# Residual stream x: DRAM copy kept in the output tensor and saved column by column at the end of the MLP

A Trainium2 kernel in raw Bass, reviewed for correctness before it was run.

## The reference

~~~python
import jax, jax.numpy as jnp
from jax import lax
import numpy as np
D_MODEL = 1024
BATCH = 1
SEQ = 1024
DEPTH = 2
HEAD_DIM = 64
N_RET_HEADS = 6
N_GM_HEADS = 4
N_FOX_HEADS = 6
D_RET = N_RET_HEADS * HEAD_DIM
D_GM = N_GM_HEADS * HEAD_DIM
D_FOX = N_FOX_HEADS * HEAD_DIM
D_MIX = D_RET + D_GM + D_FOX
CHUNK = 128
D_FF = 2816
CONV_W = 3
ROPE_BASE = 10000.0
EPS = 1e-6
NEG_INF = -1e30
SPLIT_SIZES = (D_RET, D_RET, D_RET, D_RET, D_GM, D_GM, D_FOX, D_FOX, D_FOX, N_FOX_HEADS)
D_IN = sum(SPLIT_SIZES)
kernel_name = "hybrid_retention_gmlp_fox_block"
def split_points():
    pts, acc = [], 0
    for s in SPLIT_SIZES[:-1]:
        acc += s
        pts.append(acc)
    return pts
def rms_norm(x, g):
    xf = x.astype(jnp.float32)
    y = xf * lax.rsqrt(jnp.mean(xf * xf, axis=-1, keepdims=True) + EPS)
    return (y * g.astype(jnp.float32)).astype(x.dtype)
def layer_norm(x, g, b):
    xf = x.astype(jnp.float32)
    mu = jnp.mean(xf, axis=-1, keepdims=True)
    var = jnp.mean(jnp.square(xf - mu), axis=-1, keepdims=True)
    return (xf - mu) * lax.rsqrt(var + EPS) * g.astype(jnp.float32) + b.astype(jnp.float32)
def rotary(x):
    S = x.shape[1]
    half = HEAD_DIM // 2
    inv = ROPE_BASE ** (-jnp.arange(half, dtype=jnp.float32) / half)
    ang = jnp.arange(S, dtype=jnp.float32)[:, None] * inv[None, :]
    cos = jnp.cos(ang)[None, :, None, :]
    sin = jnp.sin(ang)[None, :, None, :]
    x1, x2 = x[..., :half], x[..., half:]
    return jnp.concatenate([x1 * cos - x2 * sin, x1 * sin + x2 * cos], axis=-1)
def retention(q, k, v):
    B, S, H, D = q.shape
    N = S // CHUNK
    gamma = 1.0 - 2.0 ** (-5.0 - jnp.arange(H, dtype=jnp.float32))
    log_g = jnp.log(gamma)
    qc = q.reshape(B, N, CHUNK, H, D)
    kc = k.reshape(B, N, CHUNK, H, D)
    vc = v.reshape(B, N, CHUNK, H, D)
    idx = jnp.arange(CHUNK, dtype=jnp.float32)
    rel = idx[:, None] - idx[None, :]
    decay = jnp.where(rel[None] >= 0,
                      jnp.exp(log_g[:, None, None] * jnp.maximum(rel, 0.0)[None]), 0.0)
    scores = jnp.einsum('bnthd,bnshd->bnhts', qc, kc) * decay[None, None]
    y_inner = jnp.einsum('bnhts,bnshe->bnthe', scores, vc)
    k_dec = jnp.exp(log_g[None, :] * (CHUNK - 1 - idx)[:, None])
    kv = jnp.einsum('bnshd,bnshe->bnhde', kc * k_dec[None, None, :, :, None], vc)
    chunk_decay = jnp.exp(log_g * CHUNK)[None, :, None, None]
    def step(state, kv_n):
        return state * chunk_decay + kv_n, state
    init = jnp.zeros((B, H, D, D), jnp.float32)
    _, prev = lax.scan(step, init, jnp.moveaxis(kv, 1, 0))
    prev = jnp.moveaxis(prev, 0, 1)
    q_dec = jnp.exp(log_g[None, :] * (idx + 1.0)[:, None])
    y_cross = jnp.einsum('bnthd,bnhde->bnthe', qc * q_dec[None, None, :, :, None], prev)
    return (y_inner + y_cross).reshape(B, S, H, D)
def chunk_spatial_gate(u, v, w_s, b_s):
    B, S, G, D = v.shape
    N = S // CHUNK
    mask = jnp.tril(jnp.ones((CHUNK, CHUNK), dtype=bool))
    w = jnp.where(mask[None], w_s, 0.0)
    vc = v.reshape(B, N, CHUNK, G, D)
    mixed = jnp.einsum('gts,bnsgd->bntgd', w, vc) + b_s.T[None, None, :, :, None]
    return u * mixed.reshape(B, S, G, D)
def forgetting_attention(q, k, v, log_f):
    B, S, H, D = q.shape
    N = S // CHUNK
    scale = D ** -0.5
    cum = jnp.transpose(jnp.cumsum(log_f, axis=1), (0, 2, 1))
    kpos = jnp.arange(S)
    def block(i):
        start = i * CHUNK
        qs = lax.dynamic_slice_in_dim(q, start, CHUNK, axis=1)
        cq = lax.dynamic_slice_in_dim(cum, start, CHUNK, axis=2)
        logits = jnp.einsum('bthd,bshd->bhts', qs, k) * scale
        logits = logits + (cq[..., :, None] - cum[..., None, :])
        qpos = start + jnp.arange(CHUNK)
        mask = kpos[None, :] <= qpos[:, None]
        logits = jnp.where(mask[None, None], logits, NEG_INF)
        p = jax.nn.softmax(logits, axis=-1)
        return jnp.einsum('bhts,bshd->bthd', p, v)
    out = lax.map(block, jnp.arange(N))
    return jnp.moveaxis(out, 0, 1).reshape(B, S, H, D)
def causal_dwconv(h, w, b):
    C = h.shape[-1]
    y = lax.conv_general_dilated(h, w[:, None, :], window_strides=(1,),
                                 padding=((CONV_W - 1, 0),),
                                 dimension_numbers=('NWC', 'WIO', 'NWC'),
                                 feature_group_count=C)
    return y + b
def setup_inputs(seed: int = 0) -> dict:
    key = jax.random.key(seed)
    ks = jax.random.split(key, 20)
    L, D = DEPTH, D_MODEL
    def nrm(k, shape, s):
        return jax.random.normal(k, shape, jnp.float32) * s
    return {
        "x": nrm(ks[0], (BATCH, SEQ, D), 1.0),
        "c": nrm(ks[1], (BATCH, D), 1.0),
        "ada_w": nrm(ks[2], (L, D, 6 * D), 0.5 * D ** -0.5),
        "ada_b": nrm(ks[3], (L, 6 * D), 0.02),
        "norm1_g": 1.0 + nrm(ks[4], (L, D), 0.02),
        "w_in": nrm(ks[5], (L, D, D_IN), D ** -0.5),
        "ret_norm_g": 1.0 + nrm(ks[6], (L, N_RET_HEADS, HEAD_DIM), 0.02),
        "gm_ln_g": 1.0 + nrm(ks[7], (L, D_GM), 0.02),
        "gm_ln_b": nrm(ks[8], (L, D_GM), 0.02),
        "gm_ws": nrm(ks[9], (L, N_GM_HEADS, CHUNK, CHUNK), CHUNK ** -0.5),
        "gm_bs": 1.0 + nrm(ks[10], (L, N_GM_HEADS, CHUNK), 0.02),
        "fox_qn_g": 1.0 + nrm(ks[11], (L, HEAD_DIM), 0.02),
        "fox_kn_g": 1.0 + nrm(ks[12], (L, HEAD_DIM), 0.02),
        "fox_bf": jax.random.uniform(ks[13], (L, N_FOX_HEADS), jnp.float32, 2.0, 6.0),
        "w_o": nrm(ks[14], (L, D_MIX, D), D_MIX ** -0.5),
        "norm2_g": 1.0 + nrm(ks[15], (L, D), 0.02),
        "w_up": nrm(ks[16], (L, D, 2 * D_FF), D ** -0.5),
        "conv_w": nrm(ks[17], (L, CONV_W, 2 * D_FF), CONV_W ** -0.5),
        "conv_b": nrm(ks[18], (L, 2 * D_FF), 0.02),
        "w_down": nrm(ks[19], (L, D_FF, D), D_FF ** -0.5),
    }
def reference(x, c, ada_w, ada_b, norm1_g, w_in, ret_norm_g, gm_ln_g, gm_ln_b, gm_ws, gm_bs,
              fox_qn_g, fox_kn_g, fox_bf, w_o, norm2_g, w_up, conv_w, conv_b, w_down):
    B, S, _ = x.shape
    f32 = jnp.float32
    cond = jax.nn.silu(c)
    for l in range(DEPTH):
        mod = cond @ ada_w[l] + ada_b[l]
        sh1, sc1, gt1, sh2, sc2, gt2 = [m[:, None, :] for m in jnp.split(mod, 6, axis=-1)]
        h = rms_norm(x, norm1_g[l]) * (1.0 + sc1) + sh1
        proj = h @ w_in[l]
        q_r, k_r, v_r, g_r, u_g, v_g, q_f, k_f, v_f, f_f = jnp.split(proj, split_points(), axis=-1)
        qr = rotary(q_r.reshape(B, S, N_RET_HEADS, HEAD_DIM).astype(f32))
        kr = rotary(k_r.reshape(B, S, N_RET_HEADS, HEAD_DIM).astype(f32)) * (HEAD_DIM ** -0.5)
        vr = v_r.reshape(B, S, N_RET_HEADS, HEAD_DIM).astype(f32)
        y_r = rms_norm(retention(qr, kr, vr), ret_norm_g[l]).reshape(B, S, D_RET)
        y_r = y_r * jax.nn.silu(g_r.astype(f32))
        u = jax.nn.gelu(u_g.astype(f32))
        vg = layer_norm(jax.nn.gelu(v_g.astype(f32)), gm_ln_g[l], gm_ln_b[l])
        y_g = chunk_spatial_gate(u.reshape(B, S, N_GM_HEADS, HEAD_DIM),
                                 vg.reshape(B, S, N_GM_HEADS, HEAD_DIM),
                                 gm_ws[l].astype(f32), gm_bs[l].astype(f32)).reshape(B, S, D_GM)
        qf = rms_norm(q_f.reshape(B, S, N_FOX_HEADS, HEAD_DIM).astype(f32), fox_qn_g[l])
        kf = rms_norm(k_f.reshape(B, S, N_FOX_HEADS, HEAD_DIM).astype(f32), fox_kn_g[l])
        vf = v_f.reshape(B, S, N_FOX_HEADS, HEAD_DIM).astype(f32)
        log_f = jax.nn.log_sigmoid(f_f.astype(f32) + fox_bf[l].astype(f32))
        y_f = forgetting_attention(qf, kf, vf, log_f).reshape(B, S, D_FOX)
        mix = jnp.concatenate([y_r, y_g, y_f], axis=-1).astype(x.dtype)
        x = x + gt1 * (mix @ w_o[l])
        h2 = rms_norm(x, norm2_g[l]) * (1.0 + sc2) + sh2
        up = causal_dwconv(h2 @ w_up[l], conv_w[l], conv_b[l])
        a, bv = jnp.split(up, 2, axis=-1)
        x = x + gt2 * ((jax.nn.silu(a) * bv) @ w_down[l])
    return x
_drawn_inputs = setup_inputs
def setup_inputs(seed=0):
    import zlib
    import numpy as np
    out = dict(_drawn_inputs(seed))
    spreads = {}
    factors = {'norm1_g': 6.683,
     'ret_norm_g': 8.0,
     'gm_ln_g': 8.0,
     'gm_ln_b': 8.0,
     'gm_bs': 8.0,
     'fox_qn_g': 8.0,
     'fox_kn_g': 8.0,
     'norm2_g': 6.637,
     'conv_b': 7.145}
    for name, (base, spread) in spreads.items():
        noise = np.random.default_rng([zlib.crc32(name.encode()), seed]).standard_normal(out[name].shape)
        drawn = base * np.exp(spread * noise) if base else spread * noise
        out[name] = __import__('jax').numpy.asarray(drawn.astype(out[name].dtype))
    for name, factor in factors.items():
        out[name] = (out[name] * factor).astype(out[name].dtype)
    return out
~~~

## The kernel before

This version passed the check below.

Parts that the change does not touch are left out, as marked.

~~~python
from contextlib import ExitStack
import concourse.bass as bass
from concourse import mybir
import numpy as np
F32 = mybir.dt.float32
F32R = mybir.dt.float32r
BF16 = mybir.dt.bfloat16
ALU = mybir.AluOpType
ACT = mybir.ActivationFunctionType
AX = mybir.AxisListType
P = 128
D = 1024
S = 1024
L = 2
KT = D // P
TT = S // P
HALF = 512
DH = 64
PAIRS = 3
GH = 4
DG = GH * DH
FF = 2816
FT = FF // P
GROUPS = (6, 5)
EPS = 1e-6
MROW, CROW = 96, 64
C3 = 3 * P
CV = DG + 6
MASK = -1e30
MIX_EARLY = (0, 1, 3, 4, 5, 6)
MIX_ORDER = (*MIX_EARLY, 7, 2)
class Tally:
    ORDER = (("norm1", 1), ("gm", 1), ("pair", PAIRS - 1), ("last", 1), ("wo", 1), ("norm2", 1))
    ROUND = (("upF", 1), ("upA", GROUPS[0] - 1), ("dnA", KT // 2), ("upB", GROUPS[1]), ("dnB", KT // 2))
    def __init__(self, sem, unit=1, before=0, rounds=2, **per_trip):
        per_trip.setdefault("last", per_trip.get("pair", 0))
        per_trip.setdefault("upF", per_trip.get("upA", 0))
# ... lines 38 to 65 left out
def build(nc, t):
    ctx = ExitStack()
    with ctx:
# ... lines 69 to 82 left out
        WCOL = KT * C3
# ... lines 84 to 165 left out
        rv = at("rv", [P, TT, P], F32, e_at + 20480)
        rqT = at("rqT", [P, S], F32, e_at + 24576)
        rkT = at("rkT", [P, S], F32, e_at + 28672)
        sil = at("sil", [P, S], F32, e_at + 32768)
        qd = [at(f"qd{i}", [P, P], F32, e_at + 18432 + 512 * i) for i in range(2)]
        end = e_at + 36864
        fmix = at("fmix", [P, S], F32, end)
        sc = [at(f"sc{i}", [P, 2 * P], F32, o) for i, o in enumerate((e_at + 19456, end + 4096))]
        mrow = at("mrow", [16, P], F32, end + 4096)
        assert end + 5120 <= nc.sbuf_usable_end, (end + 5120, nc.sbuf_usable_end)
        condb = at("condb", [P, D], F32, e_at)
        adat = [at(f"adat{i}", [P, 4, D], F32, hhi_at + 16384 * i) for i in range(4)]
        condo = at("condo", [P, D], F32, g_at)
        adao = [at(f"adao{i}", [P, D], F32, o) for i, o in enumerate((g_at + 4096, *(e_at + 24576 + 4096 * i for i in range(3))))]
        condm = at("condm", [P, D], F32, wlo_at[1] + 8192)
        fhi = at("fhi", [P, P * KT], F32R, whi_at[0] + 8192)
        flo = at("flo", [P, P * KT], F32R, wlo_at[0] + 8192)
        fraw = at("fraw", [P, P * KT], F32, wlo_at[0] + 8192)
        ghi_at = 4 * (KT * C3 - KT * CV)
        gvhi = at("gvhi", [P, KT * CV], F32R, whi_at[0] + ghi_at)
        gvlo = at("gvlo", [P, KT * CV], F32R, wlo_at[0] + ghi_at)
        gvraw = at("gvraw", [P, KT * CV], F32, wlo_at[0] + ghi_at)
        adam = [at(f"adam{i}", [P, D], F32, wlo_at[i] + 4096) for i in range(2)]
        ps = ctx.enter_context(nc.psum_tensor("ps", [P, 8, HALF], F32))
        xs = nc.dram_tensor("xs", [KT, P, S], F32, kind="Internal").ap()
        mixd = nc.dram_tensor("mixd", [KT, P, S], F32, kind="Internal").ap()
        cumd = nc.dram_tensor("cumd", [6, S], F32, kind="Internal").ap()
        def sem(name):
            return ctx.enter_context(nc.semaphore(name))
        updn = dict(upF=0, upA=1, upB=1)
        dn = dict(upF=1, dnA=1, dnB=1)
        full = [Tally(sem(f"full{b}"), **n) for b, n in enumerate([
            dict(gm=5, pair=8, wo=4, **updn),
            dict(gm=5, pair=8),
            dict(gm=3, pair=22, wo=4, **updn),
            dict(gm=2, pair=11),
            dict(gm=3, pair=21, **dn),
            dict(gm=2, pair=9),
            dict(norm1=1, gm=2, pair=1, norm2=1, **dn),
            dict(gm=1)])]
        free = [Tally(sem(f"free{b}"), **n) for b, n in enumerate([
            dict(gm=5, pair=10, wo=4, **updn),
            dict(gm=5, pair=9),
            dict(gm=3, pair=22, wo=4, **updn),
            dict(gm=2, pair=11),
            dict(gm=3, pair=21, **dn),
            dict(gm=2, pair=9),
            dict(norm1=1, gm=2, pair=2, norm2=1, **dn),
            dict(gm=1, pair=1)])]
        blocks = dict(upA=1, dnA=1, upB=1, dnB=1)
        f_raw = Tally(sem("f_raw"), 16, upF=1)
        w_raw = [Tally(sem("w_raw0"), 16, pair=1, wo=2, upF=0, **blocks),
                 Tally(sem("w_raw1"), 16, gm=1, pair=1, wo=1, **blocks)]
        w_hi = [Tally(sem("w_hi0"), pair=4, wo=8, **blocks), Tally(sem("w_hi1"), gm=4, pair=4, wo=4, **blocks)]
        w_lo = [Tally(sem("w_lo0"), pair=4, wo=8, **blocks), Tally(sem("w_lo1"), gm=4, pair=4, wo=4, **blocks)]
        gv_raw = Tally(sem("gv_raw"), 16, before=1, norm2=1)
        gv_hi = Tally(sem("gv_hi"), before=4, norm2=4)
        gv_lo = Tally(sem("gv_lo"), before=4, norm2=4)
        wg_raw = Tally(sem("wg_raw"), 16, pair=1)
        wg_hi = Tally(sem("wg_hi"), pair=1)
        wg_lo = Tally(sem("wg_lo"), pair=1)
        sq_done = Tally(sem("sq_done"), before=8, rounds=1, wo=8, dnB=2)
        acc_step = Tally(sem("acc_step"), before=8, rounds=1, wo=8, dnB=2)
        rstd_done = Tally(sem("rstd_done"), norm1=1, norm2=1)
        h_full = Tally(sem("h_full"), norm1=8, norm2=8)
        h_hi = Tally(sem("h_hi"), norm1=8, norm2=8, wo=8)
        h_lo = Tally(sem("h_lo"), norm1=8, norm2=8, wo=8)
        c_first = sem("c_first")
        c_in = Tally(sem("c_in"), 16, wo=1, norm2=1)
        cond_done = Tally(sem("cond_done"), before=1, wo=1, norm2=1)
        ada_in = [Tally(sem(f"ada_in{i}"), 16, before=1, wo=8, dnA=int(i == 0), dnB=int(i == 1)) for i in range(4)]
        ada_dot = Tally(sem("ada_dot"), before=16, wo=32, dnA=1, dnB=1)
        dot_kept = Tally(sem("dot_kept"), dnA=1, dnB=1)
        mod_ready = Tally(sem("mod_ready"), norm1=2, wo=3)
        x_saved = Tally(sem("x_saved"), 16, norm1=8)
        x_back = Tally(sem("x_back"), 16, wo=8)
        par_in = Tally(sem("par_in"), 16, norm1=9)
        fg_scaled = Tally(sem("fg_scaled"), gm=1)
        prep = Tally(sem("prep"), norm1=9)
        v_gelu = Tally(sem("v_gelu"), gm=8)
        ln_step = Tally(sem("ln_step"), gm=26)
        ln_rs = Tally(sem("ln_rs"), gm=2)
        ws_mask = Tally(sem("ws_mask"), gm=1)
        mix_out = Tally(sem("mix_out"), 16, gm=2, pair=1, last=0)
        gate_v = Tally(sem("gate_v"), gm=3)
        gate_s = Tally(sem("gate_s"), gm=3)
        cum_out = Tally(sem("cum_out"), 16, gm=1)
        fq_in = Tally(sem("fq_in"), pair=8)
        rq_in = Tally(sem("rq_in"), pair=8)
        f_sq = Tally(sem("f_sq"), pair=1)
        f_ss = Tally(sem("f_ss"), pair=1)
        f_rs = Tally(sem("f_rs"), pair=2)
        f_norm = Tally(sem("f_norm"), pair=1)
        cum_in = Tally(sem("cum_in"), 16, pair=2)
        neg_max = Tally(sem("neg_max"), pair=1)
        m_in = Tally(sem("m_in"), 16, pair=2)
        pv_done = Tally(sem("pv_done"), pair=24)
        den_inv = Tally(sem("den_inv"), pair=4)
        f_out = Tally(sem("f_out"), 16, pair=1, last=0)
        rot_step = Tally(sem("rot_step"), pair=8)
        sc_second = Tally(sem("sc_second"), pair=8)
        qd_done = Tally(sem("qd_done"), pair=8)
        y_done = Tally(sem("y_done"), pair=8)
        r_sq = Tally(sem("r_sq"), pair=1)
        r_rs = Tally(sem("r_rs"), pair=1)
        r_mix = Tally(sem("r_mix"), pair=2)
        st_half = Tally(sem("st_half"), pair=7)
        mix_in = Tally(sem("mix_in"), 16, last=6)
        y_lin = Tally(sem("y_lin"), upA=2, upB=2)
        y_cv = Tally(sem("y_cv"), upA=2, upB=2)
        y_silu = Tally(sem("y_silu"), upA=1, upB=1)
        g_full = Tally(sem("g_full"), upA=1, upB=1)
        g_hi = Tally(sem("g_hi"), upA=1, upB=1)
        g_lo = Tally(sem("g_lo"), upA=1, upB=1)
        x_in = [sem(f"x_in{i}") for i in range(2)]
        const_in, once, mask_zero, mask_set, out_done = (
            sem(n) for n in ("const_in", "once", "mask_zero", "mask_set", "out_done"))
        NCONST = 12
        passed = {e: sem(f"passed_{e.name}") for e in (mybir.EngineType.Pool, mybir.EngineType.SP, mybir.EngineType.PE,
                                                       mybir.EngineType.DVE)}
        def start_at_one(eng, *tallies):
            for tally in tallies:
                eng.sem_inc(tally.sem, 1)
        def own(eng):
            eng.sem_inc(passed[eng.engine], 1)
        def banks(lead):
            return ps[:, lead:lead + 2, :].rearrange("p b c -> p (b c)")
        def chunk(buf, cols, k):
            return buf[:, 0:k * cols].rearrange("p (k c) -> p k c", k=k)
        def mlp_phases(eng, l, j, up, down, between=None):
            for n, (phase_up, phase_dn) in enumerate((("upA", "dnA"), ("upB", "dnB"))):
                g = GROUPS[n]
                if n == 0:
                    up((l, "upF", j, 0), n, 0, (l, "upA", j, 0))
                with eng.Fori(1 - n, g - 1) as i:
                    up((l, phase_up, j, i + (n - 1)), n, i, (l, phase_up, j, i + n))
                up((l, phase_up, j, g - 2 + n), n, g - 1, (l, phase_dn, j, 0))
                if between is not None and n == 1 and j == 1:
                    between(l)
                with eng.Fori(0, KT // 2 - 1) as o:
                    down((l, phase_dn, j, o), n, o, (l, phase_dn, j, o + 1))
                o = KT // 2 - 1
                down((l, phase_dn, j, o), n, o, (l, "upB", j, 0) if n == 0 else (l, "upF", 1, 0) if j == 0 else None)
        def block_of(regular, first, b, pos):
            return (first if pos[1] == "upF" and b == 0 else regular[b]), P
        def arrival(b, pos):
            return f_raw if pos[1] == "upF" and b == 0 else w_raw[b]
        block = ctx.enter_context(nc.Block())
        @block.sync
        def _(sp):
# ... lines 316 to 319 left out
            for k, name in enumerate(("ident", "ones", "bones", "cos", "sin", "decay", "qdec", "kdec", "cdec")):
                dst = dict(ident=ident, ones=ones, bones=bones, cos=cos, sin=sin, decay=decay, qdec=qdec,
                           kdec=kdec, cdec=cdec)[name]
                sp.dma_start(dst.ap(), t[name]).then_inc(const_in, 16)
            sp.dma_start(n1g.ap(), t["norm1_g"]).then_inc(const_in, 16)
            sp.dma_start(n2g.ap(), t["norm2_g"]).then_inc(const_in, 16)
            sp.dma_start(adab.ap(), t["ada_b"]).then_inc(const_in, 16)
            sp.dma_start(chunk(gvraw, CV, KT), t["w_gv_next"][L - 1]).then_inc(gv_raw.sem, 16)
            with sp.Fori(0, L) as l:
                n1 = (l, "norm1")
                sp.wait_ge(ada_dot.sem, ada_dot.at(n1))
                own(sp)
                sp.wait_ge(full[6].sem, full[6].at(n1))
                own(sp)
                sp.dma_start(chunk(wraw[1], DG, KT), t["w_gu"][l]).then_inc(w_raw[1].sem, 16)
# ... lines 335 to 397 left out
                            sp.wait_ge(full[2 * b].sem, full[2 * b].at(pos))
                            own(sp)
                            sp.wait_ge(full[4 + 2 * b].sem, full[4 + 2 * b].at(pos))
                            own(sp)
                            sp.dma_start(chunk(wraw[b], P, GROUPS[n]), t[("w_dnA", "w_dnB")[n]][l, j, 2 * o + b]).then_inc(w_raw[b].sem, 16)
                        sp.wait_ge(ada_dot.sem, ada_dot.at(pos))
                        own(sp)
                        sp.dma_start(adam[n].ap(), t["ada_next"][l, 8 * j + 4 * n + o]).then_inc(ada_in[n].sem, 16)
                        if n * j == 1 and following is None:
                            sp.dma_start(chunk(gvraw, CV, KT), t["w_gv_next"][l]).then_inc(gv_raw.sem, 16)
                    mlp_phases(sp, l, j, up, down)
        @block.gpsimd
        def _(pool):
            start_at_one(pool, prep, ws_mask)
            pool.memset(maskb.ap(), 0.0).then_inc(mask_zero, 1)
            pool.memset(maskT.ap(), 0.0).then_inc(mask_zero, 1)
            pool.wait_ge(ada_in[1].sem, 16)
            for i in range(2):
                pool.dma_start(x[:, 4 * i:4 * i + 4, :], t["x"][:, 4 * i:4 * i + 4, :]).then_inc(x_in[i], 16)
            pool.wait_ge(mask_zero, 2)
            pool.affine_select(out=maskb[:, S - P:S], in_=maskb[:, S - P:S], compare_op=ALU.is_ge, fill=MASK,
                               base=0, pattern=[[-1, P]], channel_multiplier=1).then_inc(mask_set, 1)
            pool.affine_select(out=maskT.ap(), in_=maskT.ap(), compare_op=ALU.is_ge, fill=MASK,
                               base=0, pattern=[[1, P]], channel_multiplier=-1).then_inc(mask_set, 1)
            with pool.Fori(0, L) as l:
                n1 = (l, "norm1")
                for i in range(2):
                    pool.wait_ge(x_in[i], 16)
                pool.wait_ge(free[4].sem, free[4].at(n1))
                pool.wait_ge(free[6].sem, free[6].at(n1))
                pool.wait_ge(h_lo.sem, h_lo.at(n1))
                own(pool)
                for k in range(KT):
                    pool.dma_start(xs[k], x[:, k, :]).then_inc(x_saved.sem, 16)
                pool.wait_ge(full[6].sem, full[6].at(n1, 1))
                own(pool)
                for dst, src in ((cw.ap(), t["conv_w"][l]), (cb.ap(), t["conv_b"][l]), (rg.ap(), t["ret_g"][l]),
                                 (fg.ap(), t["fox_g"][l]), (bfc.ap(), t["fox_bf"][l]), (wsT.ap(), t["gm_ws"][l]),
                                 (bsc.ap(), t["gm_bs"][l]),
                                 (lng.ap(), t["ln_g"][l].partition_broadcast(P)),
                                 (lnb.ap(), t["ln_b"][l].partition_broadcast(P))):
                    pool.dma_start(dst, src).then_inc(par_in.sem, 16)
                pool.wait_ge(x_saved.sem, x_saved.at(n1, 8))
                pool.wait_ge(h_lo.sem, h_lo.at(n1, 8))
                own(pool)
                for h in range(2):
                    pool.memset(qT[h][64:128, :], 0.0).then_inc(prep.sem, 1)
                    pool.memset(kT[h][64:128, :], 0.0).then_inc(prep.sem, 1)
                pool.wait_ge(prep.sem, prep.at(n1, 4))
                own(pool)
                pool.memset(vext[:, :, :, DH:P], 1.0).then_inc(prep.sem, 1)
                for h in range(2):
                    pool.wait_ge(prep.sem, prep.at(n1, 5 + 2 * h))
                    own(pool)
                    pool.memset(qT[h][CROW:CROW + 1, :], 1.0).then_inc(prep.sem, 1)
                    pool.wait_ge(prep.sem, prep.at(n1, 6 + 2 * h))
                    own(pool)
                    pool.memset(kT[h][MROW:MROW + 1, :], 1.0).then_inc(prep.sem, 1)
                pool.wait_ge(prep.sem, prep.at(n1, 9))
                own(pool)
                pool.wait_ge(par_in.sem, par_in.at(n1, 9))
                own(pool)
                gm = (l, "gm")
                pool.affine_select(out=wsT.ap(), in_=wsT.ap(), compare_op=ALU.is_ge, fill=0.0, base=0,
                                   pattern=[[0, GH], [1, P]], channel_multiplier=-1).then_inc(ws_mask.sem, 1)
                pool.wait_ge(gate_v.sem, gate_v.at(gm, 3))
                own(pool)
# ... lines 465 to 471 left out
                def pair(pos, p, last):
# ... lines 473 to 475 left out
                    for h in range(2):
                        pool.dma_start(kT[h][CROW:CROW + 1, :], cumd[bass.ds(2 * p + h, 1), :]).then_inc(cum_in.sem, 16)
                    pool.wait_ge(free[3].sem, free[3].at(pos, 1))
                    own(pool)
                    for h in range(2):
                        pool.dma_start(qT[h][MROW:MROW + 1, :], mrow[8 * h:8 * h + 8, :]).then_inc(m_in.sem, 16)
                    if last:
                        return
                    pool.wait_ge(free[1].sem, free[1].at(pos, 9))
                    own(pool)
                    pool.dma_start(mixd[bass.ds(p + PAIRS + 2, 1)].rearrange("a p s -> p (a s)"), fmix.ap())\
                        .then_inc(f_out.sem, 16)
                    pool.wait_ge(r_mix.sem, r_mix.at(pos, 2))
                    own(pool)
                    pool.dma_start(mixd[bass.ds(p, 1)].rearrange("a p s -> p (a s)"), ry.ap()).then_inc(mix_out.sem, 16)
                with pool.Fori(0, PAIRS - 1) as p:
                    pair((l, "pair", p), p, False)
                pair((l, "last"), PAIRS - 1, True)
                wo = (l, "wo")
                pool.wait_ge(full[6].sem, full[6].at(wo))
                own(pool)
                pool.dma_start(condo.ap(), t["c"].partition_broadcast(P)).then_inc(c_in.sem, 16)
                pool.wait_ge(pv_done.sem, pv_done.at(wo))
                own(pool)
                for k in range(KT):
                    pool.dma_start(x[:, k, :], xs[k]).then_inc(x_back.sem, 16)
                pool.wait_ge(full[2].sem, full[2].at(wo, 3))
                own(pool)
                pool.dma_start(condm.ap(), t["c"].partition_broadcast(P)).then_inc(c_in.sem, 16)
            end = (L, "norm1")
            pool.wait_ge(free[4].sem, free[4].at(end))
            pool.wait_ge(free[6].sem, free[6].at(end))
            own(pool)
            pool.dma_start(t["out"], x.ap()).then_inc(out_done, 16)
            pool.wait_ge(out_done, 16)
        @block.tensor
        def _(pe):
            def three(out, ahi, alo, bhi, blo, first, last):
                pe.matmul(out, ahi, bhi, start=first, stop=False)
                pe.matmul(out, ahi, blo, start=False, stop=False)
                return pe.matmul(out, alo, bhi, start=False, stop=last)
            def tokens(b, cols, pos, n0):
                hi, lo = chunk(whi[b], cols, KT), chunk(wlo[b], cols, KT)
                for i in range(TT):
                    bank = i % 2
                    pe.wait_ge(free[bank].sem, free[bank].at(pos, n0 + i // 2))
                    for k in range(KT):
                        if i == 0 and k % 2 == 0:
                            pe.wait_ge(w_lo[b].sem, w_lo[b].at(pos, k // 2 + 1))
                        mm = three(ps[:, bank, 0:cols], hhi[:, k, i * P:(i + 1) * P], hlo[:, k, i * P:(i + 1) * P],
                                   hi[:, k, :], lo[:, k, :], k == 0, k == KT - 1)
                    mm.then_inc(full[bank].sem, 1)
            def features(lead, hi, lo, mhi, mlo, order, ready=None, part=None, done=True):
                for k in order if part is None else part:
                    if ready is not None:
                        ready(k)
                    for q, (a, m) in enumerate(((hi, mhi), (hi, mlo), (lo, mhi))):
                        for s in range(2):
                            mm = pe.matmul(ps[:, lead + s, :], a[:, k, :], m[:, k, s * HALF:(s + 1) * HALF],
                                           start=(k == order[0] and q == 0), stop=(k == order[-1] and q == 2))
                if done:
                    mm.then_inc(full[lead].sem, 1)
            def norm(pos, acc, sq):
# ... lines 539 to 547 left out
            start_at_one(pe, *full, pv_done, y_done, sc_second)
            pe.wait_ge(const_in, 16 * NCONST)
            pe.wait_ge(mask_set, 2)
            pe.wait_ge(once, 5)
            with pe.Fori(0, L) as l:
                norm((l, "norm1"), acc1, sq1)
                gm = (l, "gm")
                hi, lo = chunk(gvhi, CV, KT), chunk(gvlo, CV, KT)
                for k in range(KT):
                    pe.wait_ge(h_lo.sem, h_lo.at((l, "norm1"), k + 1))
                    if k % 2 == 0:
                        pe.wait_ge(gv_lo.sem, gv_lo.at(gm, k // 2 - 3))
# ... lines 560 to 585 left out
                def pair(pos):
# ... lines 587 to 591 left out
                    for c, part in enumerate((0, 2, 1, 3)):
# ... lines 593 to 598 left out
                        mm.then_inc(full[lead].sem, 1)
                    pe.wait_ge(prep.sem, prep.at((l, "norm1"), 9))
                    pe.wait_ge(cum_in.sem, cum_in.at(pos, 2))
                    pe.wait_ge(free[2].sem, free[2].at(pos, 2))
# ... lines 603 to 707 left out
                for o in range(KT):
# ... lines 709 to 713 left out
                    def ready(k):
                        pe.wait_ge(h_lo.sem, h_lo.at(wo, MIX_ORDER.index(k) + 1))
                    features(lead, chunk(whi[b], cols, KT)[:, :, c * P:(c + 1) * P],
                             chunk(wlo[b], cols, KT)[:, :, c * P:(c + 1) * P], hhi, hlo, MIX_ORDER, ready if o == 0 else None)
                norm((l, "norm2"), acc2, sq2)
                for j in range(2):
                    def up(pos, n, i, following):
# ... lines 721 to 729 left out
                        if both:
                            for k in range(KT):
                                pe.wait_ge(h_lo.sem, h_lo.at((l, "norm2"), k + 1))
                                for b in range(2):
                                    features(*w[b], part=(k,), done=(k == KT - 1))
# ... lines 735 to 744 left out
        def _(act):
# ... lines 746 to 768 left out
            act.activation(condb.ap(), condb.ap(), ACT.Silu).then_inc(cond_done.sem, 1)
            act.wait_ge(once, 3)
            for k in range(KT):
                act.wait_ge(x_in[k // 4], 16)
                if k >= 2:
                    act.wait_ge(acc_step.sem, k + 1)
                act.activation(sq1[k % 2].ap(), x[:, k, :], ACT.Square).then_inc(sq_done.sem, 1)
            split_gv_hi(0)
            with act.Fori(0, L) as l:
# ... lines 778 to 806 left out
                def pair(pos, following, last):
                    act.wait_ge(prep.sem, prep.at((l, "norm1"), 9))
                    for i in range(TT):
                        act.wait_ge(full[i % 2].sem, full[i % 2].at(pos, i // 2 + 1))
# ... lines 811 to 885 left out
                act.activation(condm.ap(), condm.ap(), ACT.Silu).then_inc(cond_done.sem, 1)
                act.wait_ge(par_in.sem, par_in.at(n1, 9))
                for j in range(2):
                    def split_block(b, pos):
# ... lines 890 to 894 left out
                    def up(pos, n, i, following):
# ... lines 896 to 913 left out
                        act.wait_ge(g_full.sem, g_full.at(pos, 1))
                        act.copy(ghi[:, bass.ds(i, 1), :].rearrange("p a s -> p (a s)"), ya.ap()).then_inc(g_hi.sem, 1)
                        if not lead:
                            split_block(1, following)
# ... lines 918 to 934 left out
        def _(dve):
# ... lines 936 to 948 left out
            def norm(pos, shift, scale, before_stats):
                before_stats()
                dve.wait_ge(rstd_done.sem, rstd_done.at(pos, 1))
                for k in range(KT + 1):
                    if k < KT:
                        if k >= 2:
                            dve.wait_ge(h_lo.sem, h_lo.at(pos, k - 1))
                        dve.scalar_tensor_tensor(hf[k % 2].ap(), x[:, k, :], mcol[:, scale + k:scale + k + 1], rstd.ap(),
                                                 ALU.mult, ALU.mult).then_inc(h_full.sem, 1)
                    if k > 0:
                        m = k - 1
                        dve.wait_ge(h_hi.sem, h_hi.at(pos, m + 1))
                        dve.scalar_tensor_tensor(hlo[:, m, :], hf[m % 2].ap(), mcol[:, shift + m:shift + m + 1],
                                                 hhi[:, m, :].bitcast(F32), ALU.add, ALU.subtract).then_inc(h_lo.sem, 1)
            def add_squares(acc, slot, step_pos, k, sq_pos, n):
                dve.wait_ge(sq_done.sem, sq_done.at(sq_pos, n))
# ... lines 965 to 968 left out
            start_at_one(dve, gv_lo, ada_dot, dot_kept)
            dve.memset(epsc.ap(), EPS).then_inc(once, 1)
            dve.memset(state[0].ap(), 0.0).then_inc(once, 1)
            dve.memset(state[1].ap(), 0.0).then_inc(once, 1)
            dve.memset(fss.ap(), 0.0).then_inc(once, 1)
            dve.memset(acc1.ap(), 0.0).then_inc(acc_step.sem, 1)
            dve.wait_ge(cond_done.sem, 2)
            for n in range(16):
                if n % 4 == 0:
                    dve.wait_ge(ada_in[n // 4].sem, 16)
                dve.tensor_tensor_reduce(adat[n // 4][:, n % 4, :], adat[n // 4][:, n % 4, :], condb.ap(), 1.0, 0.0,
                                         ALU.mult, ALU.add, dots[:, n:n + 1]).then_inc(ada_dot.sem, 1)
            dve.wait_ge(const_in, 16 * NCONST)
            dve.wait_ge(ada_dot.sem, 17)
            dve.wait_ge(mask_set, 2)
            dve.tensor_copy(identb.ap(), ident.ap()).then_inc(once, 1)
            for k in range(KT - 1):
                dve.wait_ge(sq_done.sem, k + 2)
# ... lines 987 to 989 left out
            with dve.Fori(0, L) as l:
                n1 = (l, "norm1")
                dve.wait_ge(free[4].sem, free[4].at(n1))
                dve.wait_ge(free[6].sem, free[6].at(n1))
                dve.wait_ge(dot_kept.sem, dot_kept.at(n1))
                dve.tensor_tensor(mcol[:, 0:16], dots[:, 0:16], adab[:, bass.ds(l, 1), 0:16].rearrange("p a c -> p (a c)"),
                                  ALU.add).then_inc(mod_ready.sem, 1)
                dve.wait_ge(mod_ready.sem, mod_ready.at(n1, 1))
                dve.scalar_tensor_tensor(mcol[:, 8:16], mcol[:, 8:16], 1.0,
                                         n1g[:, bass.ds(l, 1), :].rearrange("p a c -> p (a c)"), ALU.add, ALU.mult)\
                    .then_inc(mod_ready.sem, 1)
                dve.wait_ge(mod_ready.sem, mod_ready.at(n1, 2))
                norm(n1, 0, 8, lambda: None)
                gm = (l, "gm")
# ... lines 1004 to 1012 left out
                dve.wait_ge(ln_rs.sem, ln_rs.at(gm, 2))
                dve.wait_ge(par_in.sem, par_in.at(n1, 9))
                dve.tensor_scalar(fg[:, 0:1], fg[:, 0:1], DH ** -0.5, None, ALU.mult).then_inc(fg_scaled.sem, 1)
                for i in range(TT):
# ... lines 1017 to 1043 left out
                def pair(pos, p, following, last):
                    dve.wait_ge(prep.sem, prep.at((l, "norm1"), 9))
                    dve.wait_ge(pv_done.sem, pv_done.at(pos))
                    for i in range(TT):
# ... lines 1048 to 1054 left out
                    for i in range(TT):
                        dve.wait_ge(rq_in.sem, rq_in.at(pos, i + 1))
                        dve.tensor_copy(rv[:, i, :], ps[:, i % 2, 2 * P:C3]).then_inc(free[i % 2].sem, 1)
                        if i == 1:
                            dve.wait_ge(f_rs.sem, f_rs.at(pos, 2))
                            f = fq.ap().rearrange("p t a d -> p (t a) d")
                            dve.tensor_tensor(f, f, fss[:, :].unsqueeze(2).to_broadcast([P, 4 * TT, DH]), ALU.mult)\
                                .then_inc(f_norm.sem, 1)
                    dve.wait_ge(par_in.sem, par_in.at(n1, 9))
                    for u in range(16):
                        h, i = divmod(u, TT)
# ... lines 1066 to 1101 left out
                    for n, (h, g) in enumerate(((0, 0), (0, 1), (1, 0), (1, 1))):
                        done += 4 * g + 4
                        dve.wait_ge(pv_done.sem, pv_done.at(pos, done))
                        bank = 6 + g if h == 0 else g
                        if n:
                            before = (free[6].sem, free[6].at(pos, 2)), (free[7].sem, free[7].at(pos, 1)), \
                                (free[0].sem, free[0].at(pos, 9))
                            dve.wait_ge(*before[n - 1])
                        dve.reciprocal(rden.ap(), ps[DH:P, bank, :]).then_inc(den_inv.sem, 1)
                        dve.wait_ge(den_inv.sem, den_inv.at(pos, n + 1))
# ... lines 1112 to 1144 left out
                    if last:
                        for n, k in enumerate(MIX_ORDER[:7]):
                            dve.wait_ge(h_hi.sem, h_hi.at(following, n + 1))
                            raw = fmix.ap() if n == 6 else mixr[:, k, :]
                            dve.tensor_tensor(hlo[:, k, :], raw, hhi[:, k, :].bitcast(F32), ALU.subtract).then_inc(h_lo.sem, 1)
                    else:
                        dve.wait_ge(f_out.sem, f_out.at(pos, 1))
# ... lines 1152 to 1161 left out
                dve.tensor_tensor(hlo[:, MIX_ORDER[7], :], ry.ap(), hhi[:, MIX_ORDER[7], :].bitcast(F32), ALU.subtract)\
                    .then_inc(h_lo.sem, 1)
                dve.memset(acc2.ap(), 0.0).then_inc(acc_step.sem, 1)
                def modulation(n0, n1):
                    for n in range(n0, n1):
                        dve.wait_ge(ada_in[n % 4].sem, ada_in[n % 4].at(wo, n // 4 + 1))
# ... lines 1168 to 1172 left out
                dve.tensor_tensor(mcol[:, 16:24], dots[:, 16:24],
                                  adab[:, bass.ds(l, 1), 16:24].rearrange("p a c -> p (a c)"), ALU.add).then_inc(mod_ready.sem, 1)
                dve.wait_ge(mod_ready.sem, mod_ready.at(wo, 1))
                dve.wait_ge(x_back.sem, x_back.at(wo, 8))
# ... lines 1177 to 1200 left out
                for j in range(2):
# ... lines 1202 to 1208 left out
                    def up(pos, n, i, following):
# ... lines 1210 to 1227 left out
                        dve.tensor_tensor(glo[:, bass.ds(i, 1), :].rearrange("p a s -> p (a s)"), ya.ap(),
                                          ghi[:, bass.ds(i, 1), :].rearrange("p a s -> p (a s)").bitcast(F32), ALU.subtract).then_inc(g_lo.sem, 1)
                        if not lead:
                            split_block(1, following)
                    def down(pos, n, o, following):
# ... lines 1233 to 1237 left out
                        dve.wait_ge(ada_dot.sem, ada_dot.at(pos, 1))
                        dve.tensor_copy(dots[:, bass.ds(8 * j + 4 * n + o, 1)], dot[:, 0:1]).then_inc(dot_kept.sem, 1)
                        if following is None:
                            split_gv_lo(l + 1)
# ... lines 1242 to 1281 left out
def layout(v):
# ... lines 1283 to 1291 left out
    ff = w[:, :, f0 + 3 * df:]
    parts = lambda a: c(a.reshape(L, KT, P, -1).transpose(0, 2, 1, 3))
    wo = v["w_o"]
    mix = []
    for p in range(PAIRS):
        s = slice(p * P, (p + 1) * P)
        mix.append(parts(np.concatenate([qf[:, :, s], kf[:, :, s], vf[:, :, s]], axis=2)))
        mix.append(parts(np.concatenate([qr[:, :, s], kr[:, :, s], vr[:, :, s]], axis=2)))
    mix += [parts(wo[:, :, 0:C3]), parts(wo[:, :, C3:2 * C3])]
    up = v["w_up"].reshape(L, KT, P, 2, FT, P).transpose(0, 4, 3, 2, 1, 5)
    down = v["w_down"].reshape(L, 2, sum(GROUPS), P, KT, P)
    down = down.transpose(0, 1, 4, 3, 2, 5)
    ada = v["ada_w"].transpose(0, 2, 1).reshape(L, 48, P, D)
    return dict(
        x=c(v["x"][0].T.reshape(KT, P, S).transpose(1, 0, 2)),
        c=c(v["c"][0]),
        ada_next=c(np.roll(ada[:, :16], -1, axis=0)), ada_rest=c(ada[:, 16:]), ada_b=cols(v["ada_b"]),
        norm1_g=cols(v["norm1_g"]), norm2_g=cols(v["norm2_g"]),
        w_gv_next=np.roll(parts(np.concatenate([vg, ff], axis=2)), -1, axis=0), w_gu=parts(ug),
        w_mix=c(np.stack(mix, axis=1)),
        w_gate=c(np.stack([parts(gr[:, :, p * P:(p + 1) * P]) for p in range(PAIRS)], axis=1)),
        w_o2=parts(wo[:, :, 2 * C3:]),
        w_up=c(up), w_dnA=c(down[:, :, :, :, :GROUPS[0]]), w_dnB=c(down[:, :, :, :, GROUPS[0]:]),
        conv_w=c(v["conv_w"].reshape(L, 3, 2, FT, P).transpose(0, 4, 3, 2, 1)),
        conv_b=c(v["conv_b"].reshape(L, 2, FT, P).transpose(0, 3, 2, 1)),
        ret_g=c(v["ret_norm_g"].reshape(L, PAIRS, P).transpose(0, 2, 1)),
        fox_g=c(np.stack([v["fox_qn_g"], v["fox_kn_g"]], axis=2)),
        fox_bf=c(v["fox_bf"][:, :, None]),
        gm_ws=c(v["gm_ws"].transpose(0, 3, 1, 2)), gm_bs=c(v["gm_bs"].transpose(0, 2, 1)),
        ln_g=c(v["gm_ln_g"]), ln_b=c(v["gm_ln_b"]),
    )
def kernel(**inputs):
    import concourse.bacc as _bacc
    from concourse.bass_utils import run_bass_kernel_spmd as _run
    nc = _bacc.Bacc("TRN2", target_bir_lowering=False, num_devices=1)
    arrays = layout({k: np.asarray(a) for k, a in inputs.items()})
    arrays.update(tables())
    arrays = {f"in_{k}": a for k, a in arrays.items()}
    t = {k[3:]: nc.dram_tensor(k, a.shape, mybir.dt.from_np(a.dtype), kind="ExternalInput").ap() for k, a in arrays.items()}
    t["out"] = nc.dram_tensor("out", (P, KT, S), F32, kind="ExternalOutput").ap()
    build(nc, t)
    r = _run(nc, [arrays], core_ids=[0])
    out = np.asarray(r.results[0]["out"])
    return np.ascontiguousarray(out.transpose(1, 0, 2).reshape(D, S).T)[None]
~~~

## The change

The residual stream must leave SBUF during the attention part of each layer, and it was copied to an internal DRAM tensor at every layer start, then copied once more to the output at the end. This version lets the output tensor serve as that copy: the input is saved once before the layer loop, and each feature tile of x is saved as soon as the last down projection finishes it. The saves overlap the remaining down projections and the next layer's norm, and the last layer's saves are the output. The output takes the layout (KT, P, S), and the host unpacking follows it.

~~~diff
--- before.py
+++ after.py
@@ -186,9 +186,9 @@
         gvlo = at("gvlo", [P, KT * CV], F32R, wlo_at[0] + ghi_at)
         gvraw = at("gvraw", [P, KT * CV], F32, wlo_at[0] + ghi_at)
         adam = [at(f"adam{i}", [P, D], F32, wlo_at[i] + 4096) for i in range(2)]
         ps = ctx.enter_context(nc.psum_tensor("ps", [P, 8, HALF], F32))
-        xs = nc.dram_tensor("xs", [KT, P, S], F32, kind="Internal").ap()
+        xs = t["out"]
         mixd = nc.dram_tensor("mixd", [KT, P, S], F32, kind="Internal").ap()
         cumd = nc.dram_tensor("cumd", [6, S], F32, kind="Internal").ap()
         def sem(name):
             return ctx.enter_context(nc.semaphore(name))
@@ -236,9 +236,9 @@
         ada_in = [Tally(sem(f"ada_in{i}"), 16, before=1, wo=8, dnA=int(i == 0), dnB=int(i == 1)) for i in range(4)]
         ada_dot = Tally(sem("ada_dot"), before=16, wo=32, dnA=1, dnB=1)
         dot_kept = Tally(sem("dot_kept"), dnA=1, dnB=1)
         mod_ready = Tally(sem("mod_ready"), norm1=2, wo=3)
-        x_saved = Tally(sem("x_saved"), 16, norm1=8)
+        x_saved = Tally(sem("x_saved"), 16, before=8, rounds=1, dnB=2)
         x_back = Tally(sem("x_back"), 16, wo=8)
         par_in = Tally(sem("par_in"), 16, norm1=9)
         fg_scaled = Tally(sem("fg_scaled"), gm=1)
         prep = Tally(sem("prep"), norm1=9)
@@ -277,10 +277,9 @@
         g_full = Tally(sem("g_full"), upA=1, upB=1)
         g_hi = Tally(sem("g_hi"), upA=1, upB=1)
         g_lo = Tally(sem("g_lo"), upA=1, upB=1)
         x_in = [sem(f"x_in{i}") for i in range(2)]
-        const_in, once, mask_zero, mask_set, out_done = (
-            sem(n) for n in ("const_in", "once", "mask_zero", "mask_set", "out_done"))
+        const_in, once, mask_zero, mask_set = (sem(n) for n in ("const_in", "once", "mask_zero", "mask_set"))
         NCONST = 12
         passed = {e: sem(f"passed_{e.name}") for e in (mybir.EngineType.Pool, mybir.EngineType.SP, mybir.EngineType.PE,
                                                        mybir.EngineType.DVE)}
         def start_at_one(eng, *tallies):
@@ -418,27 +417,23 @@
             pool.affine_select(out=maskb[:, S - P:S], in_=maskb[:, S - P:S], compare_op=ALU.is_ge, fill=MASK,
                                base=0, pattern=[[-1, P]], channel_multiplier=1).then_inc(mask_set, 1)
             pool.affine_select(out=maskT.ap(), in_=maskT.ap(), compare_op=ALU.is_ge, fill=MASK,
                                base=0, pattern=[[1, P]], channel_multiplier=-1).then_inc(mask_set, 1)
+            for i in range(2):
+                pool.wait_ge(x_in[i], 16)
+                for k in range(4 * i, 4 * i + 4):
+                    pool.dma_start(xs[k], x[:, k, :]).then_inc(x_saved.sem, 16)
             with pool.Fori(0, L) as l:
                 n1 = (l, "norm1")
-                for i in range(2):
-                    pool.wait_ge(x_in[i], 16)
-                pool.wait_ge(free[4].sem, free[4].at(n1))
-                pool.wait_ge(free[6].sem, free[6].at(n1))
-                pool.wait_ge(h_lo.sem, h_lo.at(n1))
-                own(pool)
-                for k in range(KT):
-                    pool.dma_start(xs[k], x[:, k, :]).then_inc(x_saved.sem, 16)
                 pool.wait_ge(full[6].sem, full[6].at(n1, 1))
                 own(pool)
                 for dst, src in ((cw.ap(), t["conv_w"][l]), (cb.ap(), t["conv_b"][l]), (rg.ap(), t["ret_g"][l]),
                                  (fg.ap(), t["fox_g"][l]), (bfc.ap(), t["fox_bf"][l]), (wsT.ap(), t["gm_ws"][l]),
                                  (bsc.ap(), t["gm_bs"][l]),
                                  (lng.ap(), t["ln_g"][l].partition_broadcast(P)),
                                  (lnb.ap(), t["ln_b"][l].partition_broadcast(P))):
                     pool.dma_start(dst, src).then_inc(par_in.sem, 16)
-                pool.wait_ge(x_saved.sem, x_saved.at(n1, 8))
+                pool.wait_ge(x_saved.sem, x_saved.at(n1))
                 pool.wait_ge(h_lo.sem, h_lo.at(n1, 8))
                 own(pool)
                 for h in range(2):
                     pool.memset(qT[h][64:128, :], 0.0).then_inc(prep.sem, 1)
@@ -501,14 +496,18 @@
                     pool.dma_start(x[:, k, :], xs[k]).then_inc(x_back.sem, 16)
                 pool.wait_ge(full[2].sem, full[2].at(wo, 3))
                 own(pool)
                 pool.dma_start(condm.ap(), t["c"].partition_broadcast(P)).then_inc(c_in.sem, 16)
-            end = (L, "norm1")
-            pool.wait_ge(free[4].sem, free[4].at(end))
-            pool.wait_ge(free[6].sem, free[6].at(end))
-            own(pool)
-            pool.dma_start(t["out"], x.ap()).then_inc(out_done, 16)
-            pool.wait_ge(out_done, 16)
+                def save(o):
+                    for b in range(2):
+                        done = (l, "dnB", 1, o)
+                        pool.wait_ge(free[4 + 2 * b].sem, free[4 + 2 * b].at(done, 1))
+                        own(pool)
+                        pool.dma_start(xs[bass.ds(2 * o + b, 1)].rearrange("a p s -> p (a s)"),
+                                       x[:, bass.ds(2 * o + b, 1), :].rearrange("p a s -> p (a s)")).then_inc(x_saved.sem, 16)
+                with pool.Fori(0, KT // 2) as o:
+                    save(o)
+            pool.wait_ge(x_saved.sem, x_saved.at((L, "norm1")))
         @block.tensor
         def _(pe):
             def three(out, ahi, alo, bhi, blo, first, last):
                 pe.matmul(out, ahi, bhi, start=first, stop=False)
@@ -1327,9 +1326,9 @@
     arrays = layout({k: np.asarray(a) for k, a in inputs.items()})
     arrays.update(tables())
     arrays = {f"in_{k}": a for k, a in arrays.items()}
     t = {k[3:]: nc.dram_tensor(k, a.shape, mybir.dt.from_np(a.dtype), kind="ExternalInput").ap() for k, a in arrays.items()}
-    t["out"] = nc.dram_tensor("out", (P, KT, S), F32, kind="ExternalOutput").ap()
+    t["out"] = nc.dram_tensor("out", (KT, P, S), F32, kind="ExternalOutput").ap()
     build(nc, t)
     r = _run(nc, [arrays], core_ids=[0])
     out = np.asarray(r.results[0]["out"])
-    return np.ascontiguousarray(out.transpose(1, 0, 2).reshape(D, S).T)[None]
+    return np.ascontiguousarray(out.reshape(D, S).T)[None]
~~~

## The check

The check is the build for the chip, then a run in the instruction-level simulator with its race detector on. The run must end, and the outputs must be finite and agree with the reference within bounds. The ways it can end:

A. it passes
B. a data race: two accesses to the same memory (SBUF, PSUM or DRAM) that nothing orders, a PSUM bank conflict among them
C. a semaphore race: a wait that different increments can meet, or an increment or clear that is not ordered with a wait and can change what the wait sees
D. deadlock or hang: instructions wait on each other for ever, whether the build finds the cycle, the simulator stops, or the run times out
E. NaN or inf turns up in an output or on the way
F. wrong values: finite, but they differ from the reference by more than the check allows
G. a read of memory that was never written or still holds another tile's data, or an access out of bounds
H. the build refuses the kernel: no space, an operand or instruction that the hardware rules do not allow, or a check of the builder such as low-precision accumulation
I. the chip stops the program with an error

## The review, before the run

**Counts on `x_saved`.** Eight DMAs run before the loop, and `save` issues 2 × 4 = 8 per layer. The declaration `before=8, rounds=1, dnB=2` has the same form as `acc_step`, which already passes.
- `x_saved.at(n1)` should be 16·8 = 128 at l=0 and 256 at l=1; `x_saved.at((L, "norm1"))` should be 384.
- Pool passes each total before it issues the next group. Every wait therefore names all increments so far, and no partial sum can satisfy it.
- A leftover `x_saved.at(n1, 8)` elsewhere would hang at l=0. The only such use shown was updated.

**RAW on x at the save.** `save` waits on `free[4 + 2 * b].at(done, 1)`, then `own(pool)`, then reads column `2*o+b`.
- `dn` gives one `free[4]` and one `free[6]` per dnB trip. SP loads weight `2 * o + b` for the same b, so bank 4+2b belongs to that column.
- The old code took the end values of these two semaphores as proof that x was complete, and the same loop body serves every o.
- Round index 1 is the last round, so nothing adds to x afterwards.

**WAR on x.** The x region is reused after Pool's `prep` memsets, which follow `x_saved.at(n1)` and `h_lo.at(n1, 8)`. ACT and DVE enter the pair phase behind `prep.at(..., 9)`, and PE waits on it part-way through. The save now happens earlier than before, so this only gets looser.

**DRAM hazards on xs.**
- Save then reload: Pool passes `x_saved.at(n1)` before it issues the `x_back` loads of that layer.
- Reload then overwrite in the same layer: DVE waits `x_back.at(wo, 8)` before x is updated, and Pool's wait on `free` in dnB lies behind that chain.
- Layer 0 saves then layer 1 saves: ordered by the same waits.

**Waits removed at the loop head.** For l=1, the last save already passed `free[4]` and `free[6]` at the values the old head used. The parameter DMAs still wait `full[6].at(n1, 1)`. That matmul depends on the last squares and so on the end of the previous MLP, which covers `cw`, `cb` and the others. The lost `h_lo.at(n1)` is implied by this chain, and `h_lo.at(n1, 8)` remains.

**Deadlock.** After the `condm` load, Pool owes nobody anything until the next norm1. Its waits in `save` need only progress of SP, PE, ACT and DVE. The final wait is met by DMAs already issued.

**Indices and layout.** `xs[k]` is [P, S]. The dynamic form `"a p s -> p (a s)"` is the one used with `mixd`. Feature index is k·128+p, so `out.reshape(D, S).T` is right. Each xs tile is written before it is read, so no unwritten bytes are read.

**Build.** `x[:, bass.ds(2 * o + b, 1), :]` is a register-offset SBUF source in a DMA whose DRAM side is also dynamic. No other DMA shown has a dynamic SBUF side. The Trainium skill's page on DMA bandwidth and descriptors says entry 0 of the DGE table is the SBUF base, which makes such an address plausible. Reading an ExternalOutput tensor back is unusual, but no rule shown forbids it.

**Numerics.** Only copies move; the arithmetic is unchanged.

**Least trust.** The pre-loop `pool.wait_ge(x_in[i], 16)` goes straight into `pool.dma_start(xs[k], x[:, k, :])` with no `own(pool)`. Nearly every other wait by Pool that guards a DMA has one. If the race detector needs that increment to give the DMA the wait's ordering, the load of x and its save look unordered. Against that, nobody waits on `passed`, so it orders nothing by itself. The pre-loop `pool.wait_ge(mask_zero, 2)` guards the `affine_select` calls without it and passed, and Pool executes the x_in wait before issuing the DMA.

Chances: A 70%, B 14%, C 3%, D 3%, E 1%, F 2%, G 1%, H 5%, I 1%.

Forecast: A.

## The result

The version passed the check.

## Which parts matter

Each of these was run through the same check:

- the change without its part at lines 281 to 431 (from `const_in, once, mask_zero, mask_set, out_done = (`) of the kernel before: failed with a data race ("RaceCondition: Single-core race (core 0) / WRITE(out) without proper synchronization with prior op WRITE(out) that updates x_saved to 144, but this WRITE only waited on x_saved >= 128. Both are SDMA packets (numbered per (queue, engine) ring, over the whole run, in the order their producers registered them): prior is packets on SWDGE queue 0 (qPoolDynamic) engines 0,1,2,3,4,5,6,7,8,9,10,11,12,13,14,15 (#48 on engine 0); current is packets on SWDGE queue 0 (qPoolDynamic) engines 0,1,2,3,4,5,6,7,8,9,10,11,12,13,14,15 (#56 on engine 0): same ring (engine 0)")
- the change without its part at lines 440 to 440 (from `pool.wait_ge(x_saved.sem, x_saved.at(n1, 8))`) of the kernel before: deadlocked ("DeadlockException: Deadlock detected! / simulate(): machine quiescent with 6 timeline(s) still parked — deadlock: /   core 0 I-11158: parked on SemWait { wait: SyncWait { sync_type: semaphore, id: 145, ant_name: Some("x_saved"), wait_mode: sem_ge_reg, wait_value: None, wait_reg: Some("Pool_tmp_1432") }, receive_overhead_ns: 8 }")

## Why

**Why the first ablation races: each write to a column of `out` needs a wait that covers the previous one.** The output tensor is now written three times per column: once before the loop, then once per layer by `save`. All these DMAs leave from Pool.

Without the part at lines 281 to 431, the pre-loop saves are gone and the old eight saves at the loop head stay, beside the new ones in `save`.
- At l=0 the head saves bring `x_saved` to 8 × 16 = 128, and the wait on `x_saved.at(n1)` passes.
- The ninth DMA, `save` at o=0, b=0, raises it to 144 and writes column 0.
- The l=1 head then writes column 0 again before any further wait on `x_saved`. This is the reported pair: the prior write "updates x_saved to 144", the new one "only waited on x_saved >= 128".

The tool also says "same ring (engine 0)", so being later on one ring did not count as order.

**What orders the passing version.** All writes of one generation are waited for in full before the next generation can begin. Pool runs `pool.wait_ge(x_saved.sem, x_saved.at(n1))` in each layer between two generations of saves. With 8 DMAs before the loop and 4 × 2 per layer, the totals are 128, 256 and 384. The same wait precedes the reload `pool.dma_start(x[:, k, :], xs[k])`, so the reload sees landed data. It also precedes the `prep` memsets. ACT and DVE wait on `prep` at the start of `pair`, and PE waits on it part-way through, after its first matmuls of the phase.

**Why the second ablation deadlocks: the base must carry the count.** The new declaration has no `norm1` entry, so `x_saved.at(n1)` already stands for everything issued so far. With the old `x_saved.at(n1, 8)` the target at l=0 is 128 + 8 × 16 = 256, if `at` adds unit × n to a base, as its other uses suggest; its body is left out.
- In code order the waiter stands before the `prep` memsets.
- The increments from 128 to 256 stand further down the same Pool program, in `save`.

Pool therefore waits on itself, and the other engines park behind it. The tool names `x_saved` and a Pool register as the stuck wait. It prints no target value and no trip, so l=0 is a count and not a reading.

**The save reads x when it is final.** `free[4 + 2 * b].at(done, 1)` with `done = (l, "dnB", 1, o)` names the last of four passes over each column: dnA and dnB, for j=0 and j=1. SP fetches weight `2 * o + b` under the same b, which ties the bank to the column. Round 0 in its place would save a partial sum that is still being updated (not run). The default `rounds=2` would claim 16 saves per layer where 8 are issued, so the l=1 wait could not be met (not run).

**Reload before overwrite.** DVE waits on `x_back.at(wo, 8)`, and Pool's wait on `free` in dnB comes after that DVE work. The pass under the race detector supports this chain; the DVE lines in between are partly left out.

**Not settled.** No run removes the wait on `free` in `save`, the final wait on 384, or the host-side reshape alone. No run adds or removes `own(pool)` around the new DMAs, so the pass shows only that the two new waits without it were accepted.

## On a chip

The simulator pass does not show how a chip handles reading an ExternalOutput tensor back during the run, or a DMA with register offsets on both its SBUF and DRAM sides; nothing shown measures either. The ordering itself rests on full completion counts, which is the ordering that the Trainium skill's page on DMA bandwidth and descriptors says a kernel author has.

## The review in hindsight

The forecast was right, and the step that decided it was the count of `x_saved`: 128, 256 and 384, with Pool passing "each total before it issues the next group". The first ablation breaks exactly that property. The second bears out the hang in the sentence "A leftover `x_saved.at(n1, 8)` elsewhere would hang at l=0."; the message does not show the trip.

Two places were weaker. The DRAM section gives write against write a single line, "Layer 0 saves then layer 1 saves: ordered by the same waits". The pair of pre-loop saves against layer 0 saves is not named, although the same counts cover it. The first ablation shows that repeated writes to `out` were where a race lay close.

The place of least trust was the absence of `own(pool)` after the `x_in` wait. The argument there, "nobody waits on `passed`", was stated flatly while many lines are left out. The stronger closing argument was the next one: `mask_zero` guards `affine_select` without `own(pool)` in a version that passed, though `affine_select` is a Pool compute instruction and not a DMA.

## What to carry to other kernels

When a DRAM buffer gains a second writer or its save moves, list every write to one column over all trips and check that each waits for the full semaphore total that includes the previous one. Being later on the same DMA ring does not order a DMA after an earlier DMA's write to the same bytes: the tool reported a race between two writes on one ring. When increments move to another phase, recompute the target of every remaining wait, because an offset that was right for the old phase can ask for increments that the waiter itself issues later.
